# A change to a kernel

A Trainium2 kernel in raw Bass. Each change is traced through the code before it is run; then its result is given, and at the end why.

## The inputs

From the reference program:

~~~python
D_MODEL = 2048
BATCH = 1
SEQ = 256
DEPTH = 1
S5_WIDTH = D_MODEL // 2
S5_GROUP = 16
S5_GROUPS = S5_WIDTH // S5_GROUP
S5_STATE = 64
S5_DT_MIN = 0.001
S5_DT_MAX = 0.1
DN_HEADS = 8
DN_DK = 128
DN_DV = 128
DN_QK_WIDTH = DN_HEADS * DN_DK
DN_V_WIDTH = DN_HEADS * DN_DV
DN_CONV = 4
DN_CHUNK = 64
DN_DT_MIN = 0.001
DN_DT_MAX = 0.1
FFN_DIM = 5632
FFN_CONV = 3
NORM_EPS = 1e-6
OFF_U = S5_WIDTH
OFF_QKV = OFF_U + 2 * DN_QK_WIDTH + DN_V_WIDTH
OFF_Z = OFF_QKV + DN_V_WIDTH
OFF_BETA = OFF_Z + DN_HEADS
OFF_ALPHA = OFF_BETA + DN_HEADS
OFF_GS = OFF_ALPHA + D_MODEL
N_IN = OFF_GS + D_MODEL
SPLITS = [OFF_U, OFF_QKV, OFF_Z, OFF_BETA, OFF_ALPHA, OFF_GS]
GRID_W = 64
CTX_LEN = 256
D_MIX = D_MODEL
D_ATTN = D_MIX // 2
D_RWKV = D_MIX - D_ATTN
HEAD_DIM = 64
N_HEADS_A = D_ATTN // HEAD_DIM
N_KV_HEADS = 4
GQA_GROUP = N_HEADS_A // N_KV_HEADS
WINDOW = 128
BLOCK = 128
BAND = BLOCK + 2 * WINDOW
ROPE_BASE = 10000.0
RWKV_HEAD = 64
N_HEADS_R = D_RWKV // RWKV_HEAD
def setup_inputs(seed=0):
    out = dict(first_inputs(seed))
    for name, value in second_inputs(seed + 1).items():
        if name != "x":
            out[name + "_2"] = value
    return out
def setup_inputs(seed=0):
    import zlib
    import numpy as np
    out = dict(_drawn_inputs(seed))
    spreads = {}
    factors = {'mix_norm_w': 4.271,
     's5_log_dt': 38.352,
     's5_a_re': 64.0,
     's5_a_im': 38.128,
     's5_b_re': 52.584,
     's5_b_im': 54.912,
     's5_c_re': 53.32,
     's5_c_im': 53.736,
     'dn_norm_w': 8.0,
     'ffn_norm_w': 3.855,
     'final_norm_w': 2.742,
     'ada_b_2': 2.781,
     'norm1_g_2': 5.249,
     'norm2_g_2': 26.113,
     'attn_sink_2': 8.0,
     'w_up_2': 13.557,
     'k_k_2': 200.0,
     'k_a_2': 5.173,
     'lnx_g_2': 172.43,
     'lnx_b_2': 200.0,
     'w0_2': 3.664}
    for name, (base, spread) in spreads.items():
        noise = np.random.default_rng([zlib.crc32(name.encode()), seed]).standard_normal(out[name].shape)
        drawn = base * np.exp(spread * noise) if base else spread * noise
        out[name] = jnp.asarray(drawn.astype(out[name].dtype))
    for name, factor in factors.items():
        out[name] = (out[name] * factor).astype(out[name].dtype)
    return out
~~~

## The kernel

This version passes the check below. Parts that the changes do not touch are left out, as marked.

~~~python
import concourse.bass as bass
from concourse import mybir
from contextlib import ExitStack
import numpy as np
F32 = mybir.dt.float32
F32R = mybir.dt.float32r
U32 = mybir.dt.uint32
ALU = mybir.AluOpType
ACT = mybir.ActivationFunctionType
AX = mybir.AxisListType
ds = bass.ds
P = 128
# ... lines 13 to 26 left out
MAGIC = 12582912.0
# ... lines 28 to 33 left out
    def did(self, name):
        assert self.names[self.k % len(self.names)] == name, (self.names[self.k % len(self.names)], name)
        self.k += 1
        return self.sem
    def at(self, i, name):
        return self.sem, i * len(self.names) + (self.names.index(name) + 1)
    def before(self, i, bodies=1):
# ... lines 41 to 65 left out
def program(nc, d):
    ctx = ExitStack()
    with ctx:
# ... lines 69 to 73 left out
        def steps(name, names):
            return Steps(sem(name), names.split())
# ... lines 76 to 122 left out
        s_ct = sb("s_ct", [2, 4, 2, 32], TMP + 2)
        s_fr = sb("s_fr", [2, T], TMP + 4)
        s_w = sb("s_w", [12, S5_TILES], TMP + 8)
        s_c1 = sb("s_c1", [2, 2, 32], TMP + 9.5)
        s_io = sb("s_io", [T], TMP + 10)
        s_hs = sb("s_hs", [T], TMP + 11)
        s_p = sb("s_p", [2, T], 84.5)
        s_rd = s_p[:, 0, :]
# ... lines 131 to 190 left out
        def split_hi(act, rnd, k, width=PW, ring=4):
# ... lines 192 to 196 left out
            act.activation(w_hi[:, k % 4, 0:width], raw[:, k // 2 % ring, (k % 2) * PW:(k % 2) * PW + width],
                           ACT.Copy).then_inc(hi_ready, 1)
        def split_lo(dve, rnd, k, width=PW, ring=4):
# ... lines 200 to 202 left out
            dve.tensor_tensor(w_lo[:, k % 4, 0:width], raw[:, k // 2 % ring, (k % 2) * PW:(k % 2) * PW + width],
                              w_hi[:, k % 4, 0:width].bitcast(F32), ALU.subtract).then_inc(lo_ready, 1)
        def products(pe, rnd, k, tiles, bank, act_hi, act_lo, first, last, turn=None, split=None):
# ... lines 206 to 208 left out
            for n, (s, t) in enumerate(tiles):
# ... lines 210 to 275 left out
        def sum_pe(pe, p):
            pe.wait_ge(tile_sum, 17 * (p + 1))
            pe.matmul(pa[0][:, 0:T], ones[:], var[:], start=True, stop=True).then_inc(nb_p.did("sum"), 1)
        def root_act(act, n):
            act.wait_ge(*nb_v.at(n, "var"))
            act.activation(rstd[:], var[:], ACT.Sqrt).then_inc(nb_a.did("sqrt"), 1)
        def root_dve(dve, n):
            dve.wait_ge(*nb_p.at(n, "sum"))
            dve.tensor_scalar(var[:], pa[0][:, 0:T], 1.0 / D, EPS, ALU.mult, ALU.add)\
               .then_inc(nb_v.did("var"), 1)
            dve.wait_ge(*nb_a.at(n, "sqrt"))
            dve.reciprocal(rstd[:], rstd[:]).then_inc(nb_v.did("rec"), 1)
            dve.wait_ge(*nb_v.at(n, "rec"))
        def scaled_dve(dve, q, w, out, r, x=x):
            for t in range(4 * q, 4 * q + 4):
                last = dve.scalar_tensor_tensor(out[:, t, :], x[:, t, :], w(t), r, ALU.mult, ALU.mult)
            last.then_inc(nb_v.did(HQ[q]), 1)
        def split_quarter_act(act, q, out_hi, n, shift=None, h=hf):
            act.wait_ge(*nb_v.at(n, HQ[q]))
            if shift is None:
                last = act.activation(out_hi[:, 4 * q:4 * q + 4, :], h[:, 4 * q:4 * q + 4, :], ACT.Copy)
            else:
                for t in range(4 * q, 4 * q + 4):
                    last = act.activation(out_hi[:, t, :], h[:, t, :], ACT.Identity, bias=shift(t))
            last.then_inc(sa.did(f"hi{q}"), 1)
        def split_quarter_dve(dve, m, q, out_lo, out_hi, shift=None, h=hf):
            s = slice(4 * q, 4 * q + 4)
            dve.wait_ge(*sa.at(m, f"hi{q}"))
            if shift is None:
                last = dve.tensor_tensor(out_lo[:, s, :], h[:, s, :], out_hi[:, s, :].bitcast(F32), ALU.subtract)
            else:
                for t in range(4 * q, 4 * q + 4):
                    last = dve.scalar_tensor_tensor(out_lo[:, t, :], h[:, t, :], shift(t),
                                                    out_hi[:, t, :].bitcast(F32), ALU.add, ALU.subtract)
            last.then_inc(sv.did(f"lo{q}"), 1)
        def scale_and_split_dve(dve, m, w, r, out_lo, out_hi, shift=None):
            for q in range(5):
                if q < 4:
                    scaled_dve(dve, q, w, hf, r)
                if q:
                    split_quarter_dve(dve, m, q - 1, out_lo, out_hi, shift)
        def split_act(act, m, out_hi, n, shift=None):
            for q in range(4):
                act.wait_ge(*nv.at(n, ("h0", "h1", "h2", "h")[q]))
                if shift is None:
                    act.activation(out_hi[:, 4 * q:4 * q + 4, :], hf[:, 4 * q:4 * q + 4, :], ACT.Copy)\
                       .then_inc(sa.did(f"hi{q}"), 1)
                else:
                    for t in range(4 * q, 4 * q + 4):
                        last = act.activation(out_hi[:, t, :], hf[:, t, :], ACT.Identity, bias=shift(t))
                    last.then_inc(sa.did(f"hi{q}"), 1)
        def split_dve(dve, m, out_lo, out_hi, shift=None):
            for q in range(4):
                s = slice(4 * q, 4 * q + 4)
                dve.wait_ge(*sa.at(m, f"hi{q}"))
                if shift is None:
                    last = dve.tensor_tensor(out_lo[:, s, :], hf[:, s, :], out_hi[:, s, :].bitcast(F32), ALU.subtract)
                else:
                    for t in range(4 * q, 4 * q + 4):
                        last = dve.scalar_tensor_tensor(out_lo[:, t, :], hf[:, t, :], shift(t),
                                                        out_hi[:, t, :].bitcast(F32), ALU.add, ALU.subtract)
                last.then_inc(sv.did(f"lo{q}"), 1)
        def freed(phase, i, per, o, r_off=0):
            return free[o % 4], i * (per // 4) + (TURN0[phase] + r_off + o // 4 + 1)
        def all_freed(eng, phase):
            for n in range(4):
                eng.wait_ge(free[n], TURN0[phase])
        def settle(eng):
            eng.sem_inc(settled, 1)
        def quarters(bank):
            return bank[:].rearrange("p (m s) -> p m s", m=4)
        def b4(n):
            return quarters(pa[n])
        ADA_S5, ADA_DN, ADA_ATT = 10, 6, 8
        ada_landed = [sem("ada_landed0"), sem("ada_landed1")]
        ada_used, ada_copied, ada_cols, ada_read = sem("ada_used"), sem("ada_copied"), sem("ada_cols"), sem("ada_read")
        cv_in, ada_zero, ada_sel_set = sem("cv_in"), sem("ada_zero"), sem("ada_sel_set")
        cva = steps("cva", "silu")
        q_names = " ".join
        s5_in, s5_ct_in = [sem("s5_in0"), sem("s5_in1")], [sem("s5_ct_in0"), sem("s5_ct_in1")]
# ... lines 356 to 364 stand in the diff
            steps("unit_pe", q_names([f"sum{p}" for p in range(8)] + [f"bc{p}" for p in range(8)]))
        unv = steps("unit_dve", q_names(["zero one hot s0 s1 eps rec"] + [f"mul{p}" for p in range(8)]))
        rwa = steps("rows_act", "beta exp ln ea egc kdec cols")
        rwv = steps("rows_dve", "neg g gc kdec")
        rwp = steps("rows_pe", "cols")
        dna = steps("dn_a", q_names(["e1 bv"] + [f"vn{c}" for c in range(NCH)] + ["sq o"]))
        dnv = steps("dn_v", q_names(["df kb el qg kg kd em at aqm aq init"]
                                    + [f"ur{c} st{c}" for c in range(NCH)] + ["var"]))
        dnp = steps("dn_p", q_names(["eg be gc kt kk kq vt"] + [f"ks{c} vn{c} o{c} st{c}" for c in range(NCH)] + ["sum"]))
        dn_wide = sem("dn_wide")
        dnta, dntv = steps("dn_tail_a", "sqrt"), steps("dn_tail_v", "rec o1 o2")
        inv = [(sem(f"inv_pe{a}"), sem(f"inv_dve{a}"), tuple(v[:, 2 * a:2 * a + 2, :] for v in (i_a, i_t, i_tt, i_p)),
                pa[2 * a:2 * a + 2], "tt") for a in range(2)]
        branch_done = sem("branch_done")
        glu_v = steps("glu_v", "out")
        mrg_v, mrg_a, mrg_lo = steps("mrg_v", "sum"), sem("mrg_hi"), sem("mrg_lo")
        branch_lo, ones_set = sem("branch_lo"), sem("ones_set")
        conv_sum = sem("conv_sum")
        CONV0 = 72
        ff_silu, ff_prod, ff_hi, ff_lo = sem("ff_silu"), sem("ff_prod"), sem("ff_hi"), sem("ff_lo")
        def bc4(ap):
            return ap.broadcast_to([P, 4, P])
        def ada_load(sp, m):
            if m >= 2:
                sp.wait_ge(ada_used, m - 1)
            sp.dma_start(raw[:, 2 + m % 2, :], d["ada"][m:m + 1].rearrange("a p w -> p (a w)"))\
              .then_inc(ada_landed[m % 2], 16)
        def ada_chunk(pe, m, bank):
            c = m % 4
            pe.wait_ge(ada_landed[m % 2], (m // 2 + 1) * 16)
            w = raw[:, 2 + m % 2, :]
            for t in range(4):
                mm = pe.matmul(bank[32 * t:32 * t + 2, :], cve[:, 4 * c + t, :], w[:, t * 512:t * 512 + 512],
                               start=c == 0, stop=c == 3)
            mm.then_inc(ada_used, 1)
        def ada_columns(pe, b, row, out):
            pe.wait_ge(ada_copied, b + 1)
            for s in range(4):
                mm = pe.matmul(out[:, 2 * s:2 * s + 2], row[:, s * P:s * P + P], ada_sel[:], start=True, stop=True)
            mm.then_inc(ada_cols, 1)
        def ada_act(act, b, row, bank):
            act.wait_ge(ada_used, b * 4 + 4)
            if b:
                act.wait_ge(ada_cols, b)
            act.activation(row[:], bank[:], ACT.Copy).then_inc(ada_copied, 1)
        def ada_dve(dve, b, out):
            dve.wait_ge(ada_cols, b + 1)
            m = out[:, 0:8].rearrange("p (n s) -> p n s", s=2)
            last = dve.tensor_tensor(mod[:, 4 * b:4 * b + 4], m[:, :, 0], pcol("ada_b", 4 * b, 4), ALU.add)
            if b < 8:
                last = dve.tensor_tensor(modc[:, 4 * b:4 * b + 4], m[:, :, 1], pcol("ada_b", 4 * b, 4), ALU.add)
            last.then_inc(ada_read, 1)
        def ada_sel_dve(dve, link):
            link(dve.tensor_tensor(ada_sel[:], ident[:, 0:2], ident[:, 32:34], ALU.add))
            link(dve.tensor_tensor(ada_sel[:], ada_sel[:], ident[:, 64:66], ALU.add))
            dve.tensor_tensor(ada_sel[:], ada_sel[:], ident[:, 96:98], ALU.add).then_inc(ada_sel_set, 1)
        def pieces(pe, phase, rounds, r_off, act_hi, act_lo, k_tiles, bank, guard):
            per = 8 if k_tiles == 8 else 4
            for i in range(rounds):
                rnd = ROUND0[phase] + r_off + i
                for k in range(8):
                    o = k if k_tiles == 8 else k // 2
                    half = 0 if k_tiles == 8 else k % 2
                    if half == 0:
                        guard(pe, i * per + o)
                    pe.wait_ge(lo_ready, rnd * 8 + k + 1)
                    for s in range(8):
                        t = half * 8 + s
                        hi, lo = (w[:, k % 4, s * P:s * P + P] for w in (w_hi, w_lo))
                        first, end = half == 0 and s == 0, (k_tiles == 8 or half == 1) and s == 7
                        pe.matmul(bank(i * per + o), lo, act_hi[:, t, :], start=first, stop=False)
                        pe.matmul(bank(i * per + o), hi, act_lo[:, t, :], start=False, stop=False)
                        mm = pe.matmul(bank(i * per + o), hi, act_hi[:, t, :], start=False, stop=end)
                        if s in (2, 5):
                            yield
                    mm.then_inc(used, 1)
                    yield
        def gate_bank(n):
            return po[1 + n % 3][:, 0:T]
        def glu_bank(n):
            return po[n % 3][:, 0:T]
        def three_banks(phase, first):
            def guard(pe, n):
                if n >= 3:
                    pe.wait_ge(free[(n - 3) % 4], TURN0[phase] + first + (n - 3) // 4 + 1)
            return guard
        def s5_coef_act(act):
            act.activation(s_w[:, 0, :], pcol("log_dt", 0, 32), ACT.Exp).then_inc(s5ca.did("dt"), 1)
            for _ in range(3):
                yield
            act.wait_ge(*s5cv.at(0, "p1"))
            act.activation(s_w[:, 2, :], s_w[:, 1, :], ACT.Exp).then_inc(s5ca.did("mag"), 1)
            act.wait_ge(*s5cv.at(0, "p2"))
            act.activation(s_w[:, 6, :], s_w[:, 3, :], ACT.Sin).then_inc(s5ca.did("sin"), 1)
            act.activation(s_w[:, 7, :], s_w[:, 3, :], ACT.Sin, scale=0.5).then_inc(s5ca.did("half"), 1)
            yield
        def s5_coef_dve(dve, link):
            w = lambda n: s_w[:, n, :]
            lr, li = pcol("a_re", 0, 32), pcol("a_im", 0, 32)
            dve.wait_ge(*s5ca.at(0, "dt"))
            link(dve.tensor_tensor(w(3), li, w(0), ALU.mult))
            dve.tensor_tensor(w(1), lr, w(0), ALU.mult).then_inc(s5cv.did("p1"), 1)
            link(dve.tensor_scalar(w(4), w(3), 1 / TWO_PI, MAGIC, ALU.mult, ALU.add))
            link(dve.tensor_scalar(w(4), w(4), MAGIC, None, ALU.subtract))
            for part in (6.28125, 0.0019350051879882812, 3.0199159819567e-07):
                link(dve.scalar_tensor_tensor(w(3), w(4), -part, w(3), ALU.mult, ALU.add))
            link(dve.tensor_scalar(w(5), w(3), 1 / TWO_PI, None, ALU.mult))
            dve.tensor_scalar(w(3), w(3), PI_IN, -PI_IN, ALU.min, ALU.max).then_inc(s5cv.did("p2"), 1)
            yield
            dve.wait_ge(*s5ca.at(0, "half"))
            link(dve.tensor_tensor(w(7), w(7), w(7), ALU.mult))
            link(dve.tensor_scalar(w(7), w(7), -2.0, 1.0, ALU.mult, ALU.add))
            link(dve.tensor_tensor(w(8), w(7), w(2), ALU.mult))
            link(dve.tensor_scalar(w(8), w(8), 1.0, None, ALU.subtract))
            link(dve.tensor_tensor(w(9), w(6), w(2), ALU.mult))
            link(dve.tensor_tensor(w(10), lr, lr, ALU.mult))
            yield
            link(dve.tensor_tensor(w(11), li, li, ALU.mult))
            link(dve.tensor_tensor(w(10), w(10), w(11), ALU.add))
            link(dve.reciprocal(w(10), w(10)))
            link(dve.tensor_tensor(w(11), w(8), lr, ALU.mult))
            link(dve.tensor_tensor(w(6), w(9), li, ALU.mult))
            link(dve.tensor_tensor(w(11), w(11), w(6), ALU.add))
            yield
            link(dve.tensor_tensor(w(11), w(11), w(10), ALU.mult))
            link(dve.tensor_tensor(w(6), w(9), lr, ALU.mult))
            link(dve.tensor_tensor(w(7), w(8), li, ALU.mult))
            link(dve.tensor_tensor(w(6), w(6), w(7), ALU.subtract))
            link(dve.tensor_tensor(w(6), w(6), w(10), ALU.mult))
            dve.tensor_scalar(w(7), w(6), -1.0, None, ALU.mult).then_inc(s5cv.did("done"), 1)
            yield
        S5_N = 32
        ADA_AT = [[] for _ in range(S5_N)]
        ADA_END = [(b + 1) * S5_N // ADA_S5 - 1 for b in range(ADA_S5)]
        for _b in range(ADA_S5):
            _first = _b * S5_N // ADA_S5
            for _c in range(4):
                ADA_AT[max(_first, ADA_END[_b] - 3 + _c)].append(4 * _b + _c)
        def ada_out(b):
            return po[0][:, b % 2 * 8:b % 2 * 8 + 8]
        def s5_pool(pool):
            pool.wait_ge(conv_read, 24)
            pool.dma_start(s_io[:], d["iota"]).then_inc(io_in, 16)
            for i in range(8):
                if i >= 2:
                    pool.wait_ge(s5_bu, 4 * (i - 1))
                pool.dma_start(s_bt[:, i % 2], d["s5_b"][i:i + 1].rearrange("a p r n -> p (a r) n")).then_inc(s5_in[i % 2], 16)
                if i >= 2:
                    pool.wait_ge(*s5v.at(4 * (i - 2) + 3, "c3"))
                pool.dma_start(s_ct[:, i % 2], d["s5_c"][i:i + 1].rearrange("a p q r n -> p (a q) r n"))\
                    .then_inc(s5_ct_in[i % 2], 16)
        def gate_out(act, n):
            act.wait_ge(used, (ROUND0["w_in"] + 10) * 8 + 2 * n + 2)
            act.activation(gates[:, n, :], gate_bank(n), ACT.Copy).then_inc(free[n % 4], 1)
        def gate_sigmoid(act, i):
            act.wait_ge(free[3], TURN0["w_in"] + 10 + i + 1)
# ... lines 521 to 526 stand in the diff
                if n >= 2:
                    act.wait_ge(*s5v.at(n - 2, "x1"))
                act.activation(s_sin[:, b, 0, :], s_fr[:, b, :], ACT.Sin, scale=2 * PI_IN).then_inc(s5g.did("sp"), 1)
                act.activation(s_sin[:, b, 1, :], s_fr[:, b, :], ACT.Sin, scale=-2 * PI_IN).then_inc(s5g.did("sn"), 1)
                if n:
                    act.wait_ge(*s5g.at(n - 1, "cos"))
                act.activation(s_hs[:], s_fr[:, b, :], ACT.Sin, scale=PI_IN).then_inc(s5g.did("hs"), 1)
                act.wait_ge(*s5g.at(n, "hs"))
                act.activation(s_hs[:], s_hs[:], ACT.Square).then_inc(s5g.did("sq"), 1)
            def cosine(n):
                act.wait_ge(*s5g.at(n, "sq"))
                if n >= 2:
                    act.wait_ge(*s5v.at(n - 2, "x0"))
                act.activation(s_cos[:, n % 2, :], s_hs[:], ACT.Copy, scale=-2.0, bias=1.0).then_inc(s5g.did("cos"), 1)
# ... lines 541 to 546 stand in the diff
                i, q = n // 4, n % 4
                rnd = ROUND0["w_in"] + 10 + i
                if n:
# ... lines 550 to 555 stand in the diff
                    if ADA_END[b] + 1 == n:
                        ada_act(act, b, ada_row, pa[3])
                if n + 1 < S5_N:
                    cosine(n + 1)
                if q == 1 and i:
                    gelu(i - 1)
                    gate_sigmoid(act, i - 1)
            gate_out(act, S5_N - 1)
            for b in range(ADA_S5):
                if ADA_END[b] + 1 >= S5_N:
                    ada_act(act, b, ada_row, pa[3])
            gelu(7)
            gate_sigmoid(act, 7)
# ... lines 569 to 597 stand in the diff
                                         ALU.mult, ALU.subtract).then_inc(s5v.did("c2"), 1)
                dve.scalar_tensor_tensor(s_cp[:, 1, q, 32 * q:32 * q + 32], re, nci, s_c1[:, b, 1, :],
                                         ALU.mult, ALU.subtract).then_inc(s5v.did("c3"), 1)
            turns(0)
            for n in range(S5_N):
                i, q, b = n // 4, n % 4, n % 2
                rnd = ROUND0["w_in"] + 10 + i
                if n + 1 < S5_N:
                    turns(n + 1)
                readout_weights(n)
                pq = pa[b][:].rearrange("p (r t) -> p r t", r=2)
                cos = s_cos[:, b:b + 1, :].broadcast_to([P, 2, T])
                sin = s_sin[:, b, :, :]
                rho = s_w[:, 2, n:n + 1].broadcast_to([P, T])
                dve.wait_ge(*s5g.at(n, "cos"))
                dve.wait_ge(s5_bu, n + 1)
                if n:
                    dve.wait_ge(*s5v.at(n - 1, "x2"))
                dve.tensor_tensor(s_v[:], pq, cos, ALU.mult).then_inc(s5v.did("v0"), 1)
                if n + 1 < S5_N:
                    dve.wait_ge(*s5t.at(n + 1, "f2"))
                dve.tensor_tensor(s_p[:], pq[:, ::-1, :], sin, ALU.mult).then_inc(s5v.did("v1"), 1)
                split_lo(dve, rnd, 2 * q + LOOK, ring=2)
                dve.wait_ge(*s5v.at(n, "v1"))
                dve.tensor_tensor(s_v[:], s_v[:], s_p[:], ALU.add).then_inc(s5v.did("v2"), 1)
                dve.wait_ge(*s5v.at(n, "v2"))
                for r, name in enumerate(("zr", "zi")):
                    dve.tensor_tensor_scan(s_v[:, r, :], rho, s_v[:, r, :], 0.0, ALU.mult, ALU.add)\
                       .then_inc(s5v.did(name), 1)
                if n >= 2:
                    dve.wait_ge(s5_read, n - 1)
                dve.wait_ge(*s5v.at(n, "zi"))
                dve.tensor_tensor(s_x[:, b, :, :], s_v[:], cos, ALU.mult).then_inc(s5v.did("x0"), 1)
                dve.tensor_tensor(s_p[:], s_v[:, ::-1, :], sin, ALU.mult).then_inc(s5v.did("x1"), 1)
                split_lo(dve, rnd, 2 * q + 1 + LOOK, ring=2)
                dve.wait_ge(*s5v.at(n, "x1"))
                dve.tensor_tensor(s_x[:, b, :, :], s_x[:, b, :, :], s_p[:], ALU.subtract).then_inc(s5v.did("x2"), 1)
                if q == 0 and i:
                    s5_sum_dve(dve, i - 1)
                for a in range(ADA_S5):
                    if ADA_END[a] + 3 == n:
                        ada_dve(dve, a, ada_out(a))
            for a in range(ADA_S5):
                if ADA_END[a] + 3 >= S5_N:
                    ada_dve(dve, a, ada_out(a))
            s5_sum_dve(dve, 7)
        def s5_sum_dve(dve, i):
            dve.wait_ge(s5_read, 4 * i + 4)
            dve.scalar_tensor_tensor(u[:, i, :], u[:, i, :], pcol("s5_d", i), pa[2][:, 0:T], ALU.mult, ALU.add)\
               .then_inc(s5_sum, 1)
        def s5_pe(pe):
            def inputs(n):
                i, q = n // 4, n % 4
                r = slice(32 * q, 32 * q + 32)
                if q == 0:
                    pe.wait_ge(s5_in[i % 2], i // 2 * 16 + 16)
                if n >= 2:
                    pe.wait_ge(*s5v.at(n - 2, "v1"))
                for p in range(2):
                    mm = pe.matmul(pa[n % 2][:, p * T:p * T + T], s_bt[r, i % 2, p, :], u[r, i, :], start=True, stop=True)
                mm.then_inc(s5_bu, 1)
            def readout(n):
                i, q = n // 4, n % 4
                pe.wait_ge(*s5v.at(n, "x2"))
                if q == 0 and i:
                    pe.wait_ge(s5_sum, i)
                pe.matmul(pa[2][:, 0:T], s_cp[:, 0, q, :], s_x[:, n % 2, 0, :], start=q == 0, stop=False)
                pe.matmul(pa[2][:, 0:T], s_cp[:, 1, q, :], s_x[:, n % 2, 1, :], start=False, stop=q == 3)\
                  .then_inc(s5_read, 1)
            def columns(b):
                if b >= 2:
                    pe.wait_ge(ada_read, b - 1)
                ada_columns(pe, b, ada_row, ada_out(b))
            gate = pieces(pe, "w_in", 8, 10, h_hi, h_lo, 16, gate_bank, three_banks("w_in", 10))
            for n in range(S5_N):
                inputs(n)
                for _ in range(3):
                    next(gate)
                if n:
                    readout(n - 1)
# ... lines 678 to 762 left out
        def rows_act(act):
# ... lines 764 to 770 left out
            act.activation(d_g[H8, 1, :], d_g[H8, 1, :], ACT.Ln, bias=1.0).then_inc(rwa.did("ln"), 1)
# ... lines 772 to 781 left out
            act.activation(d_cols[:], pa[0][:, 0:48].rearrange("p (a b c) -> p a b c", a=2, b=3), ACT.Copy)\
# ... lines 783 to 785 left out
        def rows_dve(dve, link):
# ... lines 787 to 803 left out
            dve.tensor_tensor(g0.rearrange("p (c t) -> p c t", t=C), gcc[:, :, C - 1:C].broadcast_to([HEADS, NCH, C]),
                              gcc, ALU.subtract).then_inc(rwv.did("kdec"), 1)
# ... lines 806 to 808 left out
        def rows_pe(pe):
# ... lines 810 to 812 left out
            for t in range(2):
                for n, r in enumerate((d_rows[H8, 0, :], d_rows[H8, 2, :], d_g[H8, 0, :])):
# ... lines 815 to 957 left out
        def dn_act(act, i):
# ... lines 959 to 965 left out
            for a in range(2):
                for t in range(2):
                    m = a * 2 + t
                    last = act.activation(d_bv[:, m, :], pa[3][:, m * P:m * P + P], ACT.Copy,
                                          scale=d_cols[:, t, 1, 2 * i + a:2 * i + a + 1])
# ... lines 971 to 977 left out
            for c in range(NCH):
# ... lines 979 to 981 left out
                act.activation(d_vn[r], pa[1][r, 0:2 * P].rearrange("p (a n) -> p a n", a=2), ACT.Copy)\
# ... lines 983 to 989 left out
            act.activation(d_o[:], b2, ACT.Copy).then_inc(dna.did("o"), 1)
# ... lines 991 to 1008 left out
        def dn_dve(dve, i):
# ... lines 1010 to 1015 left out
            for a in range(2):
                for t in range(2):
                    last = dve.tensor_scalar(d_e1[:, 2 * a + t, :], pa[0][:, a * T + t * P:a * T + t * P + P],
                                             d_cols[:, t, 0, 2 * i + a:2 * i + a + 1], 0.0, ALU.subtract, ALU.min)
# ... lines 1020 to 1040 left out
            dve.tensor_tensor(i_a[:], b4(0), i_a[:], ALU.mult).then_inc(dnv.did("at"), 1)
# ... lines 1042 to 1048 left out
            for c in range(NCH):
# ... lines 1050 to 1053 left out
                dve.tensor_tensor(d_ur[r], bv, pa[0][r, 0:2 * P].rearrange("p (a n) -> p a n", a=2),
                                  ALU.subtract).then_inc(dnv.did(f"ur{c}"), 1)
# ... lines 1056 to 1192 left out
        zr = sb("zr", [8, T], H0)
# ... lines 1194 to 1214 left out
        j_a = {x: pair(f"j_a_{x}", [4, C], A0 + 16 + 2 * n, 1) for n, x in enumerate("cl")}
        j_inv = {x: pair(f"j_inv_{x}", [4, C], A0 + 20 + 2 * n, 1) for n, x in enumerate("cl")}
# ... lines 1217 to 1228 left out
        k_rst, k_rows, k_gt = (sb(n, [T], R4 + o) for o, n in enumerate(("k_rst", "k_rows", "k_gt")))
# ... lines 1230 to 1280 left out
        X, I, inv_bank = (pa[2], po[2]), (pa[0], po[0], pa[1], po[1]), (pa[3], po[3])
# ... lines 1282 to 1284 left out
        def mix_scales(dve, link, row, scale, g):
            link(dve.scalar_tensor_tensor(nscale[:, row, :], scale, 1.0, pcol(g, 0, KD), ALU.add, ALU.mult))
        def project2(pe):
            def piece(rnd, k, o, half, wide, turn):
# ... lines 1289 to 1294 left out
                for n, (s, t) in enumerate(tiles):
# ... lines 1296 to 1365 left out
        def under_q_act(act):
            for s in range(32):
                if s + 1 in NORM_AT:
# ... lines 1369 to 1374 left out
                    act.activation(n_sqs[:, j % 2, :], zk[:, j, :], ACT.Square, scale=pcol("k_k", j))\
# ... lines 1376 to 1379 left out
                if s - 1 in VT_AT:
                    j = VT_AT[s - 1]
                    act.wait_ge(vtp, j + 1)
                    act.activation(t_v[:, :, j * P:j * P + P], pa[1][:].rearrange("p (n c) -> p n c", n=4), ACT.Copy)\
# ... lines 1384 to 1407 left out
                    dve.tensor_tensor(tile, tile, t_rot[:], ALU.add).then_inc(rov.did("add"), 1)
# ... lines 1409 to 1445 left out
        def att_exp_act(act, b, heads):
            st = t_st[b % 2]
            for n in heads:
                if n == 0:
                    act.wait_ge(*asv.at(b, "n"))
                act.activation(t_s[b % 2][:, n, :], t_s[b % 2][:, n, :], ACT.Exp, bias=st[:, 1, n:n + 1], scale=0.125,
# ... lines 1452 to 1455 left out
        def att_act(act, b):
            def turned(n):
                act.wait_ge(*atp.at(b, f"t{n}"))
                act.activation(t_pt[:, n], quarters(po[n % 2]), ACT.Copy).then_inc(ata.did(f"t{n}"), 1)
# ... lines 1460 to 1469 left out
            act.activation(q[:, b, :], po[2][:, 0:T], ACT.Copy).then_inc(ata.did("o"), 1)
        def att_scores_dve(dve, b):
# ... lines 1472 to 1485 left out
            dve.tensor_tensor(st[3], sink, st[0], ALU.subtract).then_inc(asv.did("d"), 1)
# ... lines 1487 to 1498 left out
        def ffn_up_act(act, phase, f, round_act):
            def body(i, rnd, k):
# ... lines 1501 to 1508 left out
                if k % 4 == 3:
                    act.wait_ge(ff_prod, j + (KF * f + 1))
                    settle(act)
                    act.activation(f_hi[:, ds(j, 1), :], conv_v[:], ACT.Copy).then_inc(ff_hi, 1)
            round_act(act, phase, 22, body)
        def ffn_up_dve(dve, phase, f, round_dve, conv):
            def body(i, rnd, k):
# ... lines 1516 to 1521 left out
                if k % 4 == 3:
# ... lines 1523 to 1535 left out
                    dve.tensor_tensor(f_lo[:, ds(j, 1), :], conv_v[:], f_hi[:, ds(j, 1), :].bitcast(F32),
                                      ALU.subtract).then_inc(ff_lo, 1)
# ... lines 1538 to 1616 left out
        def prep_pe(pe, j, x, q):
            A, V, Q = pre_a[x], pre_v[x], pre_p[x]
# ... lines 1619 to 1625 left out
            for n, name in enumerate("sa"):
# ... lines 1627 to 1638 left out
            for e in range(2):
# ... lines 1640 to 1644 left out
                for m, src in enumerate((k_bh, k_kh)):
# ... lines 1646 to 1673 left out
            for e, mm in enumerate(heads(1, I[0:2], (k_bh[0], k_ah[1]), (k_ah[0], k_bh[1]))):
                mm.then_inc(Q.did(f"im{e}"), 1)
            pe.wait_ge(*Q.at(j, "hd1"))
            for e, mm in enumerate(heads(1, I[2:4], k_kh, k_ah)):
# ... lines 1678 to 1692 left out
            if x == "l":
# ... lines 1694 to 1696 left out
                for e, mm in enumerate(heads(1, I[0:2], k_bh, k_rh)):
                    mm.then_inc(Q.did(f"ab{e}"), 1)
            yield
            if x == "l":
# ... lines 1701 to 1703 left out
                for e, mm in enumerate(heads(1, I[0:2], k_kh, k_rh)):
# ... lines 1705 to 1714 left out
        def norm_pick(act, row):
            return act.activation(k_pick[0:32].rearrange("p (a c) -> p a c", a=2),
                                  ident[0:32, ds(row, 2)].unsqueeze(2).broadcast_to([32, 2, 64]), ACT.Copy)
        def prep_act(act, j, x, q):
            A, V, Q = pre_a[x], pre_v[x], pre_p[x]
            U = slot(x, q)
            B = slice(2 * U, 2 * U + 2)
            act.activation(k_vs[:], zv[:, ds(j, 1), cols_of(x)].rearrange("p a t -> p (a t)"), ACT.Copy)\
               .then_inc(A.did("vs"), 1)
            for n, (out, col) in enumerate(((k_s, "w0"), (k_a, "a0"))):
                for e in range(2):
                    act.wait_ge(*Q.at(j, f"a{e}"))
                    settle(act)
                    act.activation(out[e][:], I[e][:, n * T:n * T + T], ACT.Sigmoid,
                                   bias=par[:, ds(j + (COL[col] + 8 * e), 1)]).then_inc(A.did(f"{'sa'[n]}{e}"), 1)
                    if n:
                        act.wait_ge(*A.at(j, f"a{e}"))
                        settle(act)
                        act.activation(k_kd[e][:], k_a[e][:], ACT.Identity, bias=k_oka[:, ds(j, 1)],
                                       scale=par[:, ds(j + COL["k_a"], 1)]).then_inc(A.did(f"t{e}"), 1)
# ... lines 1735 to 1737 left out
            act.activation(k_vt[:, B], two(I[2]), ACT.Copy).then_inc(A.did("vt"), 1)
            for e in range(2):
                act.wait_ge(*V.at(j, f"cs{e}"))
                act.activation(k_gi[e][:], k_cs[e][:], ACT.Exp, scale=DECAY).then_inc(A.did(f"gi{e}"), 1)
                act.activation(k_g[e][:, U], k_cs[e][:], ACT.Exp, scale=-DECAY).then_inc(A.did(f"g{e}"), 1)
                yield
                act.wait_ge(*Q.at(j, f"bk{e}"))
                act.activation(k_bk[e][:, :, B], I[3 - e][:].rearrange("p (m n c) -> p m n c", m=2, n=2), ACT.Copy)\
# ... lines 1746 to 1749 left out
            for e in range(2):
                act.wait_ge(*Q.at(j, f"nv{e}"))
                act.activation(k_nv[e][:, U], two(I[2 + e]), ACT.Copy).then_inc(A.did(f"nv{e}"), 1)
            yield
            yield
        def prep_dve(dve, j, x, q):
            A, V, Q = pre_a[x], pre_v[x], pre_p[x]
# ... lines 1757 to 1762 left out
            def scale(name, e=0):
# ... lines 1764 to 1766 left out
            zr_j = tile(zr, slice(0, T))
# ... lines 1768 to 1785 left out
            if x == "l":
# ... lines 1787 to 1790 left out
                signal(dve.scalar_tensor_tensor(k_bo[:], k_bo[:], scale("r_k"), zr_j, ALU.mult, ALU.mult), "bo2")
            if x == "c":
                other, raw_k, kk_col = cols_of("l"), tile(zk, cols_of("l")), scale("k_k")
# ... lines 1794 to 1800 left out
            for e in range(2):
                dve.wait_ge(*Q.at(j, f"im{e}"))
                signal(dve.tensor_tensor(j_a[x][e][:], narrow(I[e]), all4(6), ALU.mult), f"im{e}")
# ... lines 1804 to 1846 left out
        def chunk_pe(pe, j, x, q):
            A, V, Q = ch_a[x], ch_v[x], ch_p[x]
            U = slot(x, q)
            for s in range(NCH):
# ... lines 1851 to 1880 left out
                for e in range(2):
# ... lines 1882 to 1885 left out
                    if not end:
                        settle(pe)
                        for m, w in enumerate((k_u[e][r], k_vt[r, blk, :])):
# ... lines 1889 to 1901 left out
        def chunk_act(act, j, x, q):
            for s in range(NCH):
                for e in range(2):
# ... lines 1905 to 1911 left out
                    act.activation(k_sg[e][:], k_S[e][:], ACT.Copy, scale=k_g[e][:, slot(x, q), last:last + 1])\
                       .then_inc(ch_a[x].did(f"sg{e}_{s}"), 1)
                yield
                for e in range(2):
                    r = half(order(e)[s] % 2)
                    act.wait_ge(*ch_p[x].at(j, f"u{e}_{s}"))
                    act.activation(k_u[e][r], X[e][r, P:2 * P], ACT.Copy).then_inc(ch_a[x].did(f"u{e}_{s}"), 1)
                yield
                yield
        def chunk_dve(dve, j, x, q):
            V, Q = ch_v[x], ch_p[x]
            U = slot(x, q)
            for s in range(NCH):
                zero, end = x == "c" and s == 0, x == "l" and s == NCH - 1
                if not zero:
                    for e in range(2):
# ... lines 1928 to 1931 left out
                        dve.tensor_tensor(k_ur[e][r], k_nv[e][r, U, n, :], X[e][r, P:2 * P], ALU.subtract)\
# ... lines 1933 to 1962 left out
        def post_act(act, j, q):
            act.wait_ge(*ch_p["l"].at(j, f"d0_{NCH - 1}"))
            act.activation(k_y[:], X[0][:, T:T2], ACT.Copy).then_inc(po_a.did("y0"), 1)
            yield
            act.wait_ge(*po_p.at(j, "gate"))
            act.activation(k_gt[:], I[2][:, 0:T], ACT.Copy).then_inc(po_a.did("gt"), 1)
# ... lines 1969 to 1975 left out
        def post_dve(dve, j, q):
# ... lines 1977 to 1979 left out
            def scale(name):
# ... lines 1981 to 1994 left out
            then(dve.scalar_tensor_tensor(k_y[:], k_y[:], scale("lnx_g"), k_ln[:], ALU.mult, ALU.mult), "n1")
            yield
            then(dve.scalar_tensor_tensor(k_y[:], k_y[:], scale("lnx_b"), k_bv[:, q], ALU.add, ALU.add), "n2")
            zr_j = zr[:, ds(j, 1), :].rearrange("p a t -> p (a t)")
# ... lines 1999 to 2030 left out
        def down_and_norms_act(act):
            for i in range(4):
                for q in range(24):
                    split_hi(act, i * 3 + (ROUND0["ffn_down"] + q // 8), q % 8 + LOOK, down_width(q + LOOK))
                    if q % 6 == 5:
# ... lines 2036 to 2039 left out
                        act.activation(pa[2][:, 0:T], x[:, n, :], ACT.Square, scale=pcol("final_norm", n))\
# ... lines 2041 to 2137 left out
        def block2_act(act, round_act):
            def on_kv(i, rnd, k):
                if k % 2:
                    act.wait_ge(used, rnd * 8 + k + 1)
                    settle(act)
                    act.activation(kv[:, ds(k // 2, 1), :], po[k // 2][:], ACT.Copy).then_inc(free[k // 2], 1)
# ... lines 2144 to 2148 left out
            for r in range(6, 10):
                for k in range(8):
                    rnd = r + ROUND0["w_in2"]
                    split_hi(act, rnd, k + LOOK)
                    if r < 8 and k % 2:
                        act.wait_ge(used, rnd * 8 + k + 1)
                        act.activation(q[:, (r - 6) * 4 + k // 2, :], po[k // 2][:, 0:T], ACT.Copy).then_inc(free[k // 2], 1)
# ... lines 2156 to 2166 left out
            for n, src in enumerate((q, zr)):
                for m in range(2):
                    s = slice(8 * n + 4 * m, 8 * n + 4 * m + 4)
                    act.activation(o_hi[:, s, :], src[:, 4 * m:4 * m + 4, :], ACT.Copy).then_inc(sa.did(f"hi{2 * n + m}"), 1)
# ... lines 2171 to 2177 left out
        def block2_dve(dve, round_dve, conv):
# ... lines 2179 to 2208 left out
            for r in range(6, 10):
                for k in range(8):
                    rnd = r + ROUND0["w_in2"]
                    if r >= 8 and k % 2:
                        o, n = k // 2, (r - 8) * 4 + k // 2
                        dve.wait_ge(used, rnd * 8 + k + 1)
                        shifted(dve, zr[:, n, :], po[o][:, 0:T], slice(18 + n, 19 + n), False, 40 + 2 * n, free[o])
# ... lines 2216 to 2231 left out
            for n, src in enumerate((q, zr)):
                for m in range(2):
                    s = slice(8 * n + 4 * m, 8 * n + 4 * m + 4)
                    dve.wait_ge(*sa.at(4, f"hi{2 * n + m}"))
                    dve.tensor_tensor(o_lo[:, s, :], src[:, 4 * m:4 * m + 4, :], o_hi[:, s, :].bitcast(F32), ALU.subtract)\
# ... lines 2237 to 2359 left out
        def _(act):
# ... lines 2361 to 2370 left out
            for k in range(LOOK):
                act.wait_ge(landed[k // 2], 16)
                act.activation(w_hi[:, k, :], raw[:, k // 2, (k % 2) * PW:(k % 2) * PW + PW], ACT.Copy)\
# ... lines 2374 to 2378 left out
            act.activation(graw[0:HEADS], pa[1][0:HEADS, :].rearrange("p (a t) -> p a t", a=2), ACT.Copy)\
               .then_inc(ab_read, 1)
            rows = rows_act(act)
            for r in range(2):
                for k in range(8):
                    split_hi(act, r, k + LOOK)
                    if k % 2:
                        act.wait_ge(used, r * 8 + k + 1)
                        act.activation(u[:, r * 4 + k // 2, :], evacuate(k // 2), ACT.Copy).then_inc(free[k // 2], 1)
# ... lines 2388 to 2408 left out
            for h in range(2):
                act.activation(ys_hi[:, 4 * h:4 * h + 4, :], u[:, 4 * h:4 * h + 4, :], ACT.Copy).then_inc(branch_done, 1)
# ... lines 2411 to 2413 left out
            act.activation(yd_hi[:], z[:], ACT.Copy).then_inc(branch_done, 1)
            def on_merge(i, rnd, k):
# ... lines 2416 to 2418 left out
                act.activation(m_hi[:, o, :], gates[:, o, :], ACT.Copy).then_inc(mrg_a, 1)
# ... lines 2420 to 2428 left out
        def _(dve):
# ... lines 2430 to 2451 left out
            def conv(dve, out, bank, w, taps, at):
                src = po[bank]
                ins = dve.tensor_scalar(out, src[:, 0:T], w(taps - 1), None, ALU.mult)
                for n, j in enumerate(range(taps - 2, -1, -1)):
# ... lines 2456 to 2479 left out
            dve.wait_ge(io_in, 16)
            s5_dve(dve)
            for h in range(2):
                dve.wait_ge(branch_done, h + 1)
                dve.tensor_tensor(ys_lo[:, 4 * h:4 * h + 4, :], u[:, 4 * h:4 * h + 4, :],
                                  ys_hi[:, 4 * h:4 * h + 4, :].bitcast(F32), ALU.subtract).then_inc(branch_lo, 1)
# ... lines 2486 to 2492 left out
            dve.tensor_tensor(yd_lo[:], z[:], yd_hi[:].bitcast(F32), ALU.subtract).then_inc(branch_lo, 1)
            def on_merge(i, rnd, k):
# ... lines 2495 to 2503 left out
                dve.tensor_tensor(m_lo[:, ds(n, 1), :], g, m_hi[:, ds(n, 1), :].bitcast(F32), ALU.subtract)\
# ... lines 2505 to 2522 left out
        def _(pe):
# ... lines 2524 to 2573 left out
            for n, sums in enumerate((rstd, var)):
# ... lines 2575 to 2593 left out
    before = same & (t[:, None] < t[None, :])
# ... lines 2595 to 2658 left out
def block2_layout(a, out, parts):
# ... lines 2660 to 2670 left out
    k0, v0, l0 = r0 + 1024, r0 + 2048, r0 + 3072
    pad = np.zeros((D, 96), f32)
    out["w_in2"] = tiles(np.concatenate([
        sel(k0, 1024), sel(v0, 1024), sel(1024, 512), sel(l0, 416), pad, w[:, q_cols], sel(r0, 1024)], 1))
# ... lines 2675 to 2726 left out
~~~

## The check

Each version is built for the chip and then run in the instruction-level simulator with its race detector on. The run must end, and the outputs must be finite and agree with the reference within bounds. A version can fail by a data race, a semaphore race, a deadlock, NaN or inf, wrong values, a read of memory that it has not written, or a refusal by the build. The simulator fills memory that was never written with NaN and refuses most reads of bytes that still belong to an earlier tile. The race detector takes semaphore waits and drains, with what follows from them, as order. Queue order serves between TensorE's matmuls and transposes, except in the row-tile case below; on another engine it does not order a compute instruction's write after an earlier compute instruction's read, whatever the distance. It also counts as data races, when nothing orders them, two engines on one PSUM bank and 32-partition quadrant, reads included; two matmuls from different row tiles of one tiling mode into one bank and quadrant; and two Pool instructions in which different Q7 cores both read or both write the same 16 partitions, the cores being counted from each operand's start partition. A wait on an engine's compute instruction covers its earlier compute instructions. Most reads of SBUF or PSUM bytes last written under another tensor's name are refused, padding included.

## Change 1, to the kernel above

~~~diff
--- before.py
+++ after.py
@@ -356,9 +356,10 @@
         io_in, mask_in = sem("io_in"), sem("mask_in")
         s5ca = steps("s5_coef_act", "dt mag sin half")
         s5cv = steps("s5_coef_dve", "p1 p2 done")
-        s5t = steps("s5_turns", "f0 f1 f2")
+        s5t, s5r = steps("s5_turns", "f2"), steps("s5_whole", "f0 f1")
+        s5c = steps("s5_scaled", "c0 c1")
         s5g = steps("s5_trig", "sp sn hs sq cos")
-        s5v = steps("s5_v", "c0 c1 c2 c3 v0 v1 v2 zr zi x0 x1 x2")
+        s5v = steps("s5_v", "c2 c3 v0 v1 v2 zr zi x0 x1 x2")
         s5_bu, s5_read, s5_sum, s5_gelu = sem("s5_bu"), sem("s5_read"), sem("s5_sum"), sem("s5_gelu")
         gate_done = sem("gate_done")
         una, unp = steps("unit_act", q_names([f"sq{p}" for p in range(8)] + ["sqrt"])), \
@@ -521,6 +522,22 @@
             s = slice(4 * i, 4 * i + 4)
             act.activation(gates[:, s, :], gates[:, s, :], ACT.Sigmoid).then_inc(gate_done, 1)
         def s5_act(act):
+            def turns(n):
+                th = s_w[:, 5, n:n + 1]
+                if n >= 2:
+                    act.wait_ge(*s5g.at(n - 2, "hs"))
+                act.activation(s_fr[:, n % 2, :], s_io[:], ACT.Copy, scale=th, bias=MAGIC).then_inc(s5r.did("f0"), 1)
+                act.wait_ge(*s5r.at(n, "f0"))
+                act.activation(s_fr[:, n % 2, :], s_fr[:, n % 2, :], ACT.Copy, bias=-MAGIC).then_inc(s5r.did("f1"), 1)
+            def readout_weights(n):
+                i, q, b = n // 4, n % 4, n % 2
+                if q == 0:
+                    act.wait_ge(s5_ct_in[i % 2], i // 2 * 16 + 16)
+                if n >= 2:
+                    act.wait_ge(*s5v.at(n - 2, "c3"))
+                for r, w in enumerate((6, 11)):
+                    act.activation(s_c1[:, b, r, :], s_ct[:, i % 2, q, 1, :], ACT.Copy, scale=s_w[:, w, n:n + 1])\
+                       .then_inc(s5c.did(f"c{r}"), 1)
             def trig(n):
                 b = n % 2
                 act.wait_ge(*s5t.at(n, "f2"))
@@ -541,6 +558,10 @@
             def gelu(i):
                 act.wait_ge(s5_sum, i + 1)
                 act.activation(u[:, i, :], u[:, i, :], ACT.Gelu).then_inc(s5_gelu, 1)
+            act.wait_ge(io_in, 16)
+            act.wait_ge(*s5cv.at(0, "done"))
+            turns(0)
+            readout_weights(0)
             trig(0)
             cosine(0)
             for n in range(S5_N):
@@ -550,6 +571,8 @@
                     gate_out(act, n - 1)
                 split_hi(act, rnd, 2 * q + LOOK, ring=2)
                 if n + 1 < S5_N:
+                    turns(n + 1)
+                    readout_weights(n + 1)
                     trig(n + 1)
                 split_hi(act, rnd, 2 * q + 1 + LOOK, ring=2)
                 for b in range(ADA_S5):
@@ -569,29 +592,14 @@
         def s5_dve(dve):
             def turns(n):
                 th, b = s_w[:, 5, n:n + 1], n % 2
-                if n:
-                    dve.wait_ge(*s5t.at(n - 1, "f2"))
-                if n >= 2:
-                    dve.wait_ge(*s5v.at(n - 2, "x2"))
-                dve.tensor_scalar(s_rd, s_io[:], th, MAGIC, ALU.mult, ALU.add).then_inc(s5t.did("f0"), 1)
-                dve.wait_ge(*s5t.at(n, "f0"))
-                dve.tensor_scalar(s_rd, s_rd, MAGIC, None, ALU.subtract).then_inc(s5t.did("f1"), 1)
-                dve.wait_ge(*s5t.at(n, "f1"))
-                if n >= 2:
-                    dve.wait_ge(*s5g.at(n - 2, "hs"))
-                dve.scalar_tensor_tensor(s_fr[:, b, :], s_io[:], th, s_rd, ALU.mult, ALU.subtract)\
+                dve.wait_ge(*s5r.at(n, "f1"))
+                dve.scalar_tensor_tensor(s_fr[:, b, :], s_io[:], th, s_fr[:, b, :], ALU.mult, ALU.subtract)\
                    .then_inc(s5t.did("f2"), 1)
             def readout_weights(n):
                 i, q, b = n // 4, n % 4, n % 2
-                if q == 0:
-                    dve.wait_ge(s5_ct_in[i % 2], i // 2 * 16 + 16)
-                if n >= 2:
-                    dve.wait_ge(*s5v.at(n - 2, "c3"))
-                cr, ci, nci = (s_w[:, w, n:n + 1] for w in (11, 6, 7))
-                re, im = s_ct[:, i % 2, q, 0, :], s_ct[:, i % 2, q, 1, :]
-                dve.tensor_scalar(s_c1[:, b, 0, :], im, ci, None, ALU.mult).then_inc(s5v.did("c0"), 1)
-                dve.tensor_scalar(s_c1[:, b, 1, :], im, cr, None, ALU.mult).then_inc(s5v.did("c1"), 1)
-                dve.wait_ge(*s5v.at(n, "c1"))
+                cr, nci = (s_w[:, w, n:n + 1] for w in (11, 7))
+                re = s_ct[:, i % 2, q, 0, :]
+                dve.wait_ge(*s5c.at(n, "c1"))
                 if n >= 4:
                     dve.wait_ge(s5_read, n - 3)
                 dve.scalar_tensor_tensor(s_cp[:, 0, q, 32 * q:32 * q + 32], re, cr, s_c1[:, b, 0, :],
~~~

### Trace

1. The diff, in order.
 - Step lists: `s5t` keeps only `f2`; new `s5r` (`f0 f1`) and `s5c` (`c0 c1`); `s5v` loses `c0 c1`, leaving ten names. Two more semaphores.
 - `s5_act`: new `turns` writes `s_fr[:, n % 2]` twice from `s_io` and `s_w` row 5; new `readout_weights` writes `s_c1[:, b, r]` from `s_ct` and rows 6 and 11.
 - ACT prologue: waits `io_in` and `s5cv` "done", then makes trip 0.
 - ACT loop: `turns(n + 1)`, `readout_weights(n + 1)` between the first `split_hi` and `trig(n + 1)`.
 - `s5_dve`: `turns` is only `f2`, in place on `s_fr`; `readout_weights` is only `c2`, `c3`, behind `s5c` "c1". Six waits go.

2. Counting. `at(i, name)` gives i·len+index+1. ACT emits f0(0), f1(0), f0(1), f1(1)…: `s5r.at(0,"f1")` = 2, `at(1,"f1")` = 4, `at(31,"f1")` = 64. `s5c.at(31,"c1")` = 64. DVE emits f2(0), f2(1), then c2(0), c3(0), v0…; `s5v` order is c2 c3 v0 v1 v2 zr zi x0 x1 x2, matching the emission order, with trip 31 ending at 320. In DVE trip n the emissions follow the list, so the `did` assertion holds. No remaining wait names a removed step in `s5v` or `s5t` in the printed lines.

3. Inputs of the first ACT reads. `s_io` comes by DMA; `act.wait_ge(io_in, 16)` waits for its full count. Rows 5, 6, 11 of `s_w` are written by DVE before `w(7)`, whose increment is `s5cv` "done". A wait on that covers earlier DVE instructions. Nothing printed writes these rows later. `s_ct[:, 0]` is covered by `s5_ct_in[0]` ≥ 16.

4. Is the first write of `s_fr` and `s_c1` by ACT now too early for the area's former users? `s_fr` is at TMP+4 and `s_c1` at TMP+9.5. `io_in` comes only after `pool.wait_ge(conv_read, 24)`, the guard under which Pool overwrites `s_io` at TMP+10 and `s_ct` at TMP+2. DVE work up to "done" is also covered. The former tensors at those offsets are in omitted lines, so a remainder stays open here.

5. `s_fr` reuse. f0(2) overwrites slot 0. Its last readers are sp(0), sn(0), hs(0); `act.wait_ge(*s5g.at(n - 2, "hs"))` covers all three. Its DVE writer f2(0) was awaited in `trig(0)`. f1 waits for f0. DVE's f2 waits for f1, then reads and writes the same elements in place with one access pattern. `trig` waits for f2. Trip 31 uses slot 1 behind hs(29). Every pair is ordered.

6. `s_c1` reuse. c0(2) follows `s5v.at(0,"c3")`; c3(0) covers c2(0), the two readers of slot 0. DVE's c2(n) waits for c1(n), which covers c0(n). Row mapping: formerly slot 0 was im·row 6 and slot 1 im·row 11; `enumerate((6, 11))` gives the same.

7. `s_ct` reuse by Pool. Load i waits for c3(4(i−2)+3), a DVE step, while ACT now reads `im`. c3(n) follows DVE's wait on c1(n), so load 2 after c3(3) is also after c1(3). DVE's reads of `re` lost their own `s5_ct_in` wait; c1(4i) follows ACT's wait on it, hence DVE is ordered by it too. The 16→32 increments come after c3(3), after ACT's wait for 16, so no mixed increments meet it.

8. Removed DVE waits. f2(n−1), f0, f1 and x2(n−2) protected `s_rd`, which nobody writes now. `s_p` itself: v1(n) writes after `s5v.at(n - 1, "x2")`, and x1(n) after zi, which follows v2's read. The hs(n−2) wait moved to ACT and reaches DVE through f1. The c3(n−2) wait moved with the writes of `s_c1`; the c1 wait is now on `s5c`. `s_cp` keeps `s5_read` ≥ n−3. `s_p` is first written whole by v1(0), before v2(0) reads it.

9. Does the new ACT→DVE dependence close a cycle? DVE trip n begins with f1(n+1), which ACT issues in trip n after `gate_out(n-1)` and `split_hi(2q+LOOK)`.
 - n=0: ACT needs f2(0), which DVE gives after f1(0) from the prologue. Then comes the split, then f1(1).
 - General n: DVE has issued all of trip n−1, through x2(n−1) and its two `split_lo`. `gate_out(n-1)` needs `used` at base+2n, the piece PE finishes in its trip n−1; that trip's `readout(n - 2)` needs x2(n−2), available. `LOOK` is omitted; even with 4, where the split would need one more piece, PE's trip n first half needs only v1(n−2), at q = 0 Pool's `s5_in` load, earlier lo tiles and the bank freed by gate n−3, all behind DVE trip n−1.
 - ACT trip n−1's tail: `trig(n)` needs f2(n), issued at DVE trip n−1's head, and x1(n−2); `cosine(n)` needs x0(n−2); `gelu(i-1)` at n−1=4i+1 needs the sum from DVE trip 4i. All earlier.
 - `readout_weights(n+1)` on ACT needs c3(n−1), issued, and `s_ct` load i, which needs c3(4i−5) and `s5_bu` 4(i−1). Earlier again.
 - n=31: the new calls are inside `n + 1 < S5_N`, and DVE's `turns(n + 1)` is too; DVE's `readout_weights(31)` needs c1(31), which ACT issued in trip 30. No cycle in the printed lines.

10. Modulation work: `ada_act` stands after the new calls in the trip and needs PE's trip n−1 chunks; its omitted placement in PE stays unread. It is not delayed by anything in DVE trip n beyond what step 9 admits.

11. Arithmetic. ACTIVATE does one fp32 multiply-add with a single rounding, as the Trainium skill's ScalarE page states. f0 rounds io·th+MAGIC to an integer plus MAGIC; f1 subtracts exactly. Could the residual leave ±0.5? If the exact product is at most k+0.5, its fp32 rounding is at most k+0.5, since that is representable at these sizes (under 256). So f2 still yields |s_fr| ≤ 0.5 and Sin stays in ±PI_IN. Ties picking the other integer change a turn by exactly one, harmless for sp and sn; hs is squared, so also harmless.

12. Legality. Copy with a `[P,1]` scale stands in `dn_act`; Copy with an immediate bias stands in `cosine`. The pair together is new; ScalarE takes the scale as immediate or pointer, and the bias here is an immediate. Two further semaphores: the total is in omitted lines.

13. Weighing: orders, counts and values close. The riskiest new access is ACT's in-place work on `s_fr`, closed by `act.wait_ge(*s5g.at(n - 2, "hs"))` and `dve.wait_ge(*s5r.at(n, "f1"))`. What remains is the former owner of the TMP bytes and the semaphore total. The forecast is a pass.

Verdict before the run: it passes the check (chance of passing: 85 in 100).

### Result

The version passed the check.

## Why change 1 passed

A near version failed with a data race:

~~~text
RaceCondition: Single-core race (core 0)
WRITE(s_p_99) without proper synchronization with prior op WRITE(s_p_99) which is DVE instruction #265, but this WRITE is only synchronized with DVE instructions through #261.
Prior Instruction I-5718 : DVE TensorTensor wait:S[s5_turns]>=2 out=[dt.float32@s_p_99_set:[[512, 128], [1, 512]]] in=[dt.float32@pa0_set+256:[[512, 128], [-256, 2], [1, 256]], dt.float32@s_sin_88_set:[[1024, 128], [1, 512]]] op=AluOpType.mult  update:S[s5_v]++1
[cut]
~~~

From that version to this one:

~~~diff
--- before.py
+++ after.py
@@ -525,9 +525,9 @@
             def turns(n):
                 th = s_w[:, 5, n:n + 1]
-                if n:
-                    act.wait_ge(*s5t.at(n - 1, "f2"))
-                act.activation(s_rd, s_io[:], ACT.Copy, scale=th, bias=MAGIC).then_inc(s5r.did("f0"), 1)
+                if n >= 2:
+                    act.wait_ge(*s5g.at(n - 2, "hs"))
+                act.activation(s_fr[:, n % 2, :], s_io[:], ACT.Copy, scale=th, bias=MAGIC).then_inc(s5r.did("f0"), 1)
                 act.wait_ge(*s5r.at(n, "f0"))
-                act.activation(s_rd, s_rd, ACT.Copy, bias=-MAGIC).then_inc(s5r.did("f1"), 1)
+                act.activation(s_fr[:, n % 2, :], s_fr[:, n % 2, :], ACT.Copy, bias=-MAGIC).then_inc(s5r.did("f1"), 1)
             def readout_weights(n):
                 i, q, b = n // 4, n % 4, n % 2
@@ -594,7 +594,5 @@
                 th, b = s_w[:, 5, n:n + 1], n % 2
                 dve.wait_ge(*s5r.at(n, "f1"))
-                if n >= 2:
-                    dve.wait_ge(*s5g.at(n - 2, "hs"))
-                dve.scalar_tensor_tensor(s_fr[:, b, :], s_io[:], th, s_rd, ALU.mult, ALU.subtract)\
+                dve.scalar_tensor_tensor(s_fr[:, b, :], s_io[:], th, s_fr[:, b, :], ALU.mult, ALU.subtract)\
                    .then_inc(s5t.did("f2"), 1)
             def readout_weights(n):
~~~

The riskiest point is where ACT puts its rounded turns while DVE is still using the scratch. Here `turns(n)` on ACT writes `s_fr[:, n % 2, :]` after `act.wait_ge(*s5g.at(n - 2, "hs"))`. That wait covers sp, sn and hs of trip n−2, the slot's last readers. DVE then waits for `s5r.at(n, "f1")` and finishes in place, and `trig` waits for f2.

The near version wrote `s_rd`, which is `s_p[:, 0, :]`, behind only `s5t.at(n - 1, "f2")`. The named prior instruction is v1(0): `wait:S[s5_turns]>=2` is its wait for f2(1), and it writes all 512 columns of `s_p`. DVE issues f2(1), c2(0), c3(0), v0(0), v1(0), so if #265 is v1(0), #261 is f2(1). The racing write is therefore likely f0(2) on ACT, although its own line is cut.

In the passing kernel before the change, DVE wrote `s_rd` itself behind `s5v.at(n - 2, "x2")`. The deciding rule comes from the check's statement and the message: a write on another engine needs a wait that reaches the prior write. The skill pages agree that engines synchronise only through semaphores. The near version's behaviour on a chip is not run.

The trace in hindsight. Steps 5 and 8 decided it: the `s_fr` slot is guarded by hs(n−2), and `s_p` is left to DVE alone. Step 1's "Six waits go" holds as a net count: the DVE hunk removes eight `wait_ge` lines and adds two, a net loss of six; steps 7 and 8 together account for all eight removed ones. The s5r, s5c and s5v counts of 64, 64 and 320 hold on recount. Steps 4, 9, 10 and 12 rested in part on left-out lines: the former owners of the TMP bytes, the value of `LOOK` and the rest of PE's trip, PE's modulation order and the semaphore total. The pass settles those doubts for the build and the simulator only.

To carry over. When a scratch write moves from one engine to another, look up what the scratch name aliases and check that the new engine's waits reach the last access of those bytes, since the old engine's waits do not move with it.
